# A change to a kernel

A Trainium2 kernel in raw Bass. Each change is traced through the code before it is run; then its result is given, and at the end why.

## The inputs

From the reference program:

~~~python
D_MODEL = 1024
BATCH = 1
SEQ = 512
DEPTH = 1
HEAD_DIM = 64
N_HEADS_SB = 8
N_HEADS_FOX = 8
D_SB = N_HEADS_SB * HEAD_DIM
D_FOX = N_HEADS_FOX * HEAD_DIM
D_MIX = D_SB + D_FOX
D_IN = 3 * D_SB + 3 * D_FOX + N_HEADS_FOX
D_FF = 2816
D_PLE = 256
BLOCK_Q = 128
EPS = 1e-6
FFN_RES_WEIGHT = 0.5
FORGET_BIAS_INIT = 3.0
kernel_name = "hybrid_stickbreak_fox_macaron_block"
_drawn_inputs = setup_inputs
def setup_inputs(seed: int = 0) -> dict:
    key = jax.random.key(seed)
    ks = iter(jax.random.split(key, 32))
    def dense(shape, fan_in):
        return jax.random.normal(next(ks), (DEPTH,) + shape, jnp.float32) * (fan_in ** -0.5)
    def gain(dim):
        return 1.0 + 0.02 * jax.random.normal(next(ks), (DEPTH, dim), jnp.float32)
    inp = {}
    inp["x"] = jax.random.normal(next(ks), (BATCH, SEQ, D_MODEL), jnp.float32)
    inp["p"] = jax.random.normal(next(ks), (DEPTH, BATCH, SEQ, D_PLE), jnp.float32)
    inp["ffn1_pre_g"] = gain(D_MODEL)
    inp["ffn1_w_gate"] = dense((D_MODEL, D_FF), D_MODEL)
    inp["ffn1_w_up"] = dense((D_MODEL, D_FF), D_MODEL)
    inp["ffn1_w_down"] = dense((D_FF, D_MODEL), D_FF)
    inp["ffn1_post_g"] = gain(D_MODEL)
    inp["mix_pre_g"] = gain(D_MODEL)
    inp["w_in"] = dense((D_MODEL, D_IN), D_MODEL)
    inp["b_forget"] = FORGET_BIAS_INIT + 0.5 * jax.random.normal(next(ks), (DEPTH, N_HEADS_FOX), jnp.float32)
    inp["sb_group_g"] = gain(D_SB)
    inp["fox_group_g"] = gain(D_FOX)
    inp["w_out"] = dense((D_MIX, D_MODEL), D_MIX)
    inp["mix_post_g"] = gain(D_MODEL)
    inp["ffn2_pre_g"] = gain(D_MODEL)
    inp["ffn2_w_gate"] = dense((D_MODEL, D_FF), D_MODEL)
    inp["ffn2_w_up"] = dense((D_MODEL, D_FF), D_MODEL)
    inp["ffn2_w_down"] = dense((D_FF, D_MODEL), D_FF)
    inp["ffn2_post_g"] = gain(D_MODEL)
    inp["ple_pre_g"] = gain(D_MODEL)
    inp["w_ple_gate"] = dense((D_MODEL, D_MODEL), D_MODEL)
    inp["w_ple_proj"] = dense((D_PLE, D_MODEL), D_PLE)
    inp["ple_post_g"] = gain(D_MODEL)
    return inp
def setup_inputs(seed=0):
    import zlib
    import numpy as np
    out = dict(_drawn_inputs(seed))
    spreads = {}
    factors = {'ffn1_pre_g': 3.938,
     'ffn1_post_g': 5.565,
     'mix_pre_g': 3.333,
     'sb_group_g': 23.919,
     'fox_group_g': 24.442,
     'mix_post_g': 12.32,
     'ffn2_pre_g': 24.019,
     'ffn2_post_g': 37.685,
     'ple_pre_g': 33.9,
     'ple_post_g': 24.111}
    for name, (base, spread) in spreads.items():
        noise = np.random.default_rng([zlib.crc32(name.encode()), seed]).standard_normal(out[name].shape)
        drawn = base * np.exp(spread * noise) if base else spread * noise
        out[name] = __import__('jax').numpy.asarray(drawn.astype(out[name].dtype))
    for name, factor in factors.items():
        out[name] = (out[name] * factor).astype(out[name].dtype)
    return out
~~~

## The kernel

This version passes the check below. Parts that the changes do not touch are left out, as marked.

~~~python
import concourse.bass as bass
from concourse import mybir
from contextlib import ExitStack
P = 128
SEQ = 512
D = 1024
DC = D // P
FF = 2816
FC = FF // P
HEADS = 8
HD = 64
TILES = HEADS // 2
# ... lines 13 to 21 left out
    GAIN_AT[_name] = GAIN_ROWS
    GAIN_ROWS += _rows
SLOTS = 4
STEP_UNITS = 8
STEPS = FC // 2
UP_UNITS = STEPS * STEP_UNITS
DOWN_UNITS = 2 * FC
TILE_UNITS = 12
PARTS = DC
PAIR_UNITS = 3
OUT_UNITS = PARTS + PAIR_UNITS * (DC // 2)
EARLY = 6
FIRST_AHEAD = [(), (), (), (), (0,), (1,), (2, 3), (4, 5)]
TAIL_STEPS = 2
BODY_STEPS = STEPS - TAIL_STEPS
TAIL_UNITS = 4 * TAIL_STEPS
PLE_UNITS = 20
U_UP = [0, UP_UNITS + DOWN_UNITS + TILES * TILE_UNITS + OUT_UNITS]
U_DOWN = [u + UP_UNITS for u in U_UP]
U_MIX = U_DOWN[0] + DOWN_UNITS
U_OUT = U_MIX + TILES * TILE_UNITS
U_PAIR = U_OUT + PARTS
UNITS = U_DOWN[1] + DOWN_UNITS
MIX_PAIRS = [(0, 1), (2, 5), (3, 4)]
MIX_FIRST = [(0, 0), (0, 1), (1, 0), (1, 1), (0, 2), (1, 2), (2, 0), (2, 1), (3, 0), (2, 2), (3, 2), (3, 1)]
MIX_BANK = [5, 6, 7, 0, 1, 4]
Z_AT = {0: (0, 0, 512), 1: (1, 0, 384), 3: (1, 384, 128), 2: (2, 0, 256)}
Z_BANKS = [[0], [1, 3], [2]]
Z_W = [512, 512, 256]
Z_COLS = sum(Z_W)
PART_BANKS = [[(4, 7), (4,), (1,)], [(7,), (4, 0), (1,)]]
PART_AT = [[(0, 1), (2,), (3,)], [(4,), (5, 6), (7,)]]
L_AT = {3: (0, 0, 512), 2: (1, 0, 384), 0: (1, 384, 128), 1: (2, 0, 256)}
PROJ_BANK = [5, 6, 7, 4] * 2
GATE_BANK = [4, 5, 6, 7] * 2
XT_BANK = [1, 2, 3, 0] * 2
LAST_COLS = [slice(0, 256), slice(256, 512)]
LAST_BANK = 4
N_FFN1_PRE, N_FFN1_POST, N_MIX_PRE, N_SB, N_FOX, N_MIX_POST, N_FFN2_PRE, N_FFN2_POST, N_PLE_PRE = range(9)
SQ_AT = [0, 8, 16, 24, 28, 32, 40, 48, 56, 64]
def build(nc, t, out):
    f32, f32r = mybir.dt.float32, mybir.dt.float32r
    ALU, ACT, AX = mybir.AluOpType, mybir.ActivationFunctionType, mybir.AxisListType.X
    MUL, ADD, SUB, MAX, MIN = ALU.mult, ALU.add, ALU.subtract, ALU.max, ALU.min
    def ds(start, size):
        return bass.ds(start, size)
    with ExitStack() as ctx:
        def sb(name, shape, dt=f32):
            return ctx.enter_context(nc.sbuf_tensor(name, shape, dt))
        def sem(name):
            return ctx.enter_context(nc.semaphore(name))
        def plain(ap):
            return ap.bitcast(f32)
        xT = sb("xT", [P, DC, SEQ])
        xg = sb("xg", [P, 2, DC, SEQ], f32r)
        big = sb("big", [P, 2 * FC, SEQ], f32r)
        w_raw = sb("w_raw", [P, SLOTS, 4 * P])
        w_r = sb("w_r", [P, 2, SLOTS, 4 * P], f32r)
        scratch = sb("scratch", [P, 6912])
        acc = sb("acc", [P, 2, SEQ])
        sq = sb("sq", [P, 2, SEQ])
        rms = sb("rms", [P, 2, SEQ])
# ... lines 84 to 101 left out
        o_sq = rms[:, 1, :]
        wf_r = [big[:, 30:32, :], big[:, 32:34, :]]
        oT = [big[:, 18:26, :], big[:, 26:34, :]]
        wide = big[:, 34:44, :].rearrange("p r n -> p (r n)").rearrange("p (i n) -> p i n", n=Z_COLS)
        sp_r = [wide[:, i, :] for i in range(2)]
        pt_r = [wide[:, 2 + i, :] for i in range(2)]
        w_ple = [big[:, 0:PLE_UNITS, :], big[:, FC:FC + PLE_UNITS, :]]
        pT_r = [xg[:, i, DC - 2:DC, :] for i in range(2)]
        gu = [scratch[:, i * SEQ:(i + 1) * SEQ] for i in range(4)]
        y_low = scratch[:, 2048:4096].rearrange("p (c n) -> p c n", n=SEQ)
        ple_raw = gu[0:2]
        sig = gu
        g_post = scratch[:, 2048:3072]
        p_in = scratch[:, 5120:6144].rearrange("p (b n) -> p b n", n=D_PLE)
        pT = [scratch[:, 4096 + i * SEQ:4096 + (i + 1) * SEQ] for i in range(2)]
        e_tok = [w_raw[:, i, :] for i in range(TB)] + [scratch[:, 4096 + i * SEQ:4096 + (i + 1) * SEQ] for i in range(TB)]
        y_sb = scratch[:, 2560:6656].rearrange("p (c n) -> p c n", n=SEQ)
        x_in = scratch[:, 2560:6656].rearrange("p (b n) -> p b n", n=D)
        hold = scratch[:, 0:3072].rearrange("p (c n) -> p c n", n=SEQ)
        el = scratch[:, 3072:4352]
        spf = scratch[:, 4352:5632]
        pr = scratch[:, 5632:6912]
        wf_raw = scratch[:, 6656:6720].rearrange("p (k n) -> p k n", n=HEADS)
        gains_in = scratch[0:GAIN_ROWS, 1536:1536 + P]
        const_in = scratch[:, 0:5 * P].rearrange("p (i n) -> p i n", n=P)
        scan_ones = el[0:HEADS, 0:SEQ]
        fz, fa, fl = (spf[0:HEADS, 0:SEQ], spf[0:HEADS, SEQ:2 * SEQ], pr[0:HEADS, 0:SEQ])
        bank = [ctx.enter_context(nc.psum_tensor(f"bank{i}", [P, SEQ], f32)) for i in range(8)]
        Z, O_BANK, G_BANK, L_BANKS, T_BANK = bank[0:3], bank[3], bank[4], [bank[5], bank[6]], bank[7]
        gains_loaded, b_loaded, wf_loaded, p_loaded = map(sem, ("gains_loaded", "b_loaded", "wf_loaded", "p_loaded"))
        first_gains_loaded = sem("first_gains_loaded")
        x_loaded = [sem(f"x_loaded{i}") for i in range(2)]
        raw_loaded = [sem(f"raw_loaded{i}") for i in range(SLOTS)]
        raw_loaded_2nd = [sem(f"raw_loaded_2nd{i}") for i in range(SLOTS)]
        w_hi, w_lo, w_used = sem("w_hi"), sem("w_lo"), sem("w_used")
        zeroed, consts, const_hi = sem("zeroed"), sem("consts"), sem("const_hi")
        gains_t, gains_ready, x_t = sem("gains_t"), sem("gains_ready"), sem("x_t")
        x_ready, xg_hi, xg_lo = sem("x_ready"), sem("xg_hi"), sem("xg_lo")
        squared, acc_zero, added, summed, ln_done, rms_ready = map(sem, (
            "squared", "acc_zero", "added", "summed", "ln_done", "rms_ready"))
        gate_out, up_out, silu_done, h_f, h_hi_s, h_lo_s = map(sem, (
            "gate_out", "up_out", "silu_done", "h_full", "h_hi", "h_lo"))
        y_done, y_copied, y_scaled = sem("y_done"), sem("y_copied"), sem("y_scaled")
        pad_zero = sem("pad_zero")
        wf_zero, wf_hi, wf_lo, f_done, f_step, f_act, f4_ready = map(sem, (
            "wf_zero", "wf_hi", "wf_lo", "f_done", "f_step", "f_act", "f4_ready"))
        hold_ready, qk_hi, qk_lo, v_t, v_hi, v_lo = map(sem, (
            "hold_ready", "qk_hi", "qk_lo", "v_t", "v_hi", "v_lo"))
        z_done, absz, exp_z, lnz, sp_full, sp_hi, sp_lo, tri_done, a_exp, a_hi, a_lo = map(sem, (
            "z_done", "absz", "exp_z", "lnz", "sp_full", "sp_hi", "sp_lo", "tri_done", "a_exp", "a_hi", "a_lo"))
        l_done, neg_max, p_exp, rcp, p_scaled, pt_done, pt_hi, pt_lo = map(sem, (
            "l_done", "neg_max", "p_exp", "rcp", "p_scaled", "pt_done", "pt_hi", "pt_lo"))
        o_done, o_added, o_hi, o_out = sem("o_done"), sem("o_added"), sem("o_hi"), sem("o_out")
        o_half, k_doubled = sem("o_half"), sem("k_doubled")
        fx_doubled = [sem(f"fx_doubled{hh}") for hh in range(2)]
        part_hi, part_lo = sem("part_hi"), sem("part_lo")
        fox_done, y_half, y_out = sem("fox_done"), sem("y_half"), sem("y_out")
        p_t, p_copied, p_hi, p_lo = sem("p_t"), sem("p_copied"), sem("p_hi"), sem("p_lo")
# ... lines 160 to 170 left out
        def _(sp):
# ... lines 172 to 261 left out
            def double_fx(tile):
# ... lines 263 to 265 left out
                for hh in range(2):
                    hd = 2 * tile + hh
# ... lines 268 to 271 left out
                    sp.dma_start(plain(q_aug[hh][first:first + 2, :]), plain(f4[hd:hd + 33:32, :])).then_inc(fx_doubled[hh], 16)
                    sp.dma_start(plain(k_aug[hh][first + 32:first + 34, :]),
                                 plain(f4[64 + hd:64 + hd + 33:32, :])).then_inc(fx_doubled[hh], 16)
            for tile in range(1, TILES):
# ... lines 276 to 284 left out
            for r in range(PARTS):
                if r == 6:
                    double_k(TILES - 1)
                load_unit(U_OUT + r, r % SLOTS, w_out[:, 0:TILES - 1, P * r:P * (r + 1)], TILES - 1, (TILES - 1) * P)
            double_fx(TILES - 1)
            for i in range(DC // 2):
                u = U_PAIR + PAIR_UNITS * i
                c = slice(2 * P * i, 2 * P * (i + 1))
                load_unit(u, u % SLOTS, w_out[:, TILES - 1:TILES, c], 1, 2 * P)
                for q in range(2):
                    load_unit(u + 1 + q, (u + 1 + q) % SLOTS, w_out[:, TILES + 2 * q:TILES + 2 * q + 2, c], 2)
# ... lines 296 to 366 left out
        def v_source(kind):
            return (T_BANK, O_BANK)[kind][:, :].rearrange("p (s h d) -> p s h d", s=TB, h=2)
        @block.scalar
        def _(act):
            def split_hi(u, slot, after=None):
                if after is not None:
# ... lines 373 to 477 left out
            def qk_split(tile, kind):
                first = isinstance(tile, int) and tile == 0
                act.wait_ge(hold_ready, (2, 4)[kind] if first else 6 * tile + 3 * kind + 2)
# ... lines 481 to 484 left out
            def v_split(tile, kind):
                act.wait_ge(v_t, 2 * tile + kind + 1)
                act.activation(v_r[kind][:, :, :, 0, :], v_source(kind), ACT.Copy).then_inc(v_hi, 1)
            def mixer_start():
                for j in range(EARLY, 9):
                    ahead(U_MIX, 0, TILE_UNITS, j)
                    if j == EARLY:
                        act.wait_ge(wf_zero, 2)
                        act.wait_ge(wf_loaded, 16)
                        act.activation(wf_r[0].rearrange("p a (k n) -> p (a k) n", n=P)[:, :, 0:HEADS], wf_raw,
                                       ACT.Copy).then_inc(wf_hi, 1)
                factor(N_MIX_PRE, 0, bank[2], D)
                qk_split(0, 0)
                act.wait_ge(f4_ready, 1)
                act.wait_ge(b_loaded, 16)
                act.activation(fa, fz, ACT.Abs, bias=b_col[:, :]).then_inc(f_act, 1)
                act.wait_ge(f_act, 1)
                act.activation(fa, fa, ACT.Exp, scale=-1.0).then_inc(f_act, 1)
                act.wait_ge(f_act, 2)
                act.activation(fa, fa, ACT.Ln, bias=1.0).then_inc(f_act, 1)
                ahead(U_MIX, 0, TILE_UNITS, 9)
                act.wait_ge(f_step, 4)
                act.activation(f4[0:HEADS, :], fl, ACT.Copy).then_inc(f_act, 1)
                act.wait_ge(f_act, 4)
                act.activation(f4[64:64 + HEADS, :], plain(f4[0:HEADS, :]), ACT.Copy, scale=-1.0).then_inc(f_act, 1)
                qk_split(0, 1)
# ... lines 511 to 517 stand in the diff
                    hd = 2 * j + hh
                    def unit(x):
                        if more:
                            ahead(U_MIX + TILE_UNITS, j, TILE_UNITS, 6 * hh + x)
                        elif x % 2 == 0:
                            for r, b in zip(PART_AT[hh][x // 2], PART_BANKS[hh][x // 2]):
                                act.wait_ge(w_used, U_OUT + r + 1)
                                act.activation(xg[:, 0, r, :], bank[b][:, :], ACT.Copy).then_inc(part_hi, 1)
                                ahead(U_OUT, 0, 0, r)
                    for b in range(3):
                        e = el[:, 512 * b:512 * b + Z_W[b]]
                        act.wait_ge(z_done, 3 * hd + b + 1)
                        act.activation(e, Z[b][:, 0:Z_W[b]], ACT.Abs).then_inc(absz, 1)
                        act.wait_ge(absz, 3 * hd + b + 1)
                        act.activation(e, e, ACT.Exp, scale=-1.0).then_inc(exp_z, 1)
                        act.wait_ge(exp_z, 3 * hd + b + 1)
                        act.activation(e, e, ACT.Ln, bias=1.0).then_inc(lnz, 1)
                    for b in range(3):
# ... lines 536 to 543 stand in the diff
                        first = 512 * lb + at
                        act.wait_ge(neg_max, 4 * hd + (1, 3, 3, 4)[i])
                        act.activation(pr[:, first:first + w], src, ACT.Exp, bias=stat[:, 0, b:b + 1],
# ... lines 547 to 552 stand in the diff
                    for b in range(3):
                        c = slice(512 * b, 512 * b + Z_W[b])
                        act.activation(el[:, c], Z[b][:, 0:Z_W[b]], ACT.Exp).then_inc(a_exp, 1)
                        act.wait_ge(a_exp, 3 * hd + b + 2)
                        act.activation(sp_r[0][:, c], el[:, c], ACT.Copy).then_inc(a_hi, 1)
                    softmax_exp(3, 1)
                    unit(2)
                    unit(3)
                    if hh == 1 and more:
                        qk_split(j + 1, 0)
                    def out_copy(kind):
                        act.wait_ge(o_done, 2 * hd + kind + 2)
                        act.activation(o_sum[halves[hh], kind, :], O_BANK[halves[0], :], ACT.Copy).then_inc(o_half, 1)
                    def out_hi(kind, gain):
                        if hh == 0:
                            return
                        act.wait_ge(o_added, 2 * hd + kind + 2)
                        g = gains[:, ds(GAIN_AT[gain] + j, 1)]
                        act.activation(oT[0][:, ds(j + 4 * kind, 1), :], o_sum[:, kind, :].unsqueeze(1), ACT.Copy,
                                       scale=g).then_inc(o_hi, 1)
                        act.wait_ge(added, SQ_AT[N_SB] + 2 * j + kind)
                        act.activation(o_sq, o_sum[:, kind, :], ACT.Square).then_inc(squared, 1)
                    out_copy(0)
                    for b in range(3):
                        c = slice(512 * b, 512 * b + Z_W[b])
                        act.wait_ge(pt_done, 3 * hd + b + 1)
                        act.activation(pt_r[0][:, c], (T_BANK, L_BANKS[1], L_BANKS[0])[b][:, 0:Z_W[b]],
# ... lines 580 to 587 stand in the diff
                    out_copy(1)
                    out_hi(1, "fox_group_g")
            act.wait_ge(consts, CONSTS)
            act.activation(const_r[:, :, :], const_in, ACT.Copy).then_inc(const_hi, 1)
            act.wait_ge(gains_ready, 1)
            def early(base, stride):
                def between(k):
                    if k >= 2:
                        ahead(base, 0, stride, k - 2)
                return between
            def first_units(k):
                if k < SLOTS:
                    split_hi(k, k)
                for j in FIRST_AHEAD[k]:
                    ahead(U_UP[0], 0, STEP_UNITS, j)
            prep(0, N_FFN1_PRE, "ffn1_pre_g", None, first_units)
            up(0, bank[7])
            down(0)
            prep(1, N_MIX_PRE, "mix_pre_g", U_DOWN[0], early(U_MIX, TILE_UNITS))
            mixer_start()
            act.sem_inc(a_exp, 1)
            with act.Fori(0, TILES - 1) as j:
                mixer_tile(j, True)
            mixer_tile(TILES - 1, False)
            for i in range(DC // 2):
                base = U_PAIR + PAIR_UNITS * i
                ahead(base, 0, 0, 0)
# ... lines 615 to 678 left out
        def _(dve):
# ... lines 680 to 692 left out
            def add(n_zero, at, slot=0, src=None, par=0):
# ... lines 694 to 697 left out
                dve.tensor_tensor(acc[:, slot, :], acc[:, slot, :], sq[:, par, :] if src is None else src, ADD).then_inc(added, 1)
# ... lines 699 to 794 left out
            def hold_tile_column(c, src):
                scale = HD ** -0.5 if c in (0, 3) else 1.0
                dve.scalar_tensor_tensor(hold[:, c, :], src, scale, rms[:, 0, :], MUL, MUL).then_inc(hold_ready, 1)
# ... lines 798 to 806 left out
            def v_split(tile, kind):
                dve.wait_ge(v_hi, 2 * tile + kind + 1)
                dve.tensor_tensor(v_r[kind][:, :, :, 1, :], v_source(kind), plain(v_r[kind][:, :, :, 0, :]),
                                  SUB).then_inc(v_lo, 1)
            def mixer_start():
# ... lines 812 to 815 left out
                        cols = [w.rearrange("p a (k n) -> p (a k) n", n=P)[:, :, 0:HEADS] for w in wf_r]
                        dve.tensor_tensor(cols[1], wf_raw, plain(cols[0]), SUB).then_inc(wf_lo, 1)
                dve.memset(scan_ones, 1.0).then_inc(f_step, 1)
                dve.wait_ge(rms_ready, N_MIX_PRE + 1)
                dve.memset(acc[:, 0, :], 0.0).then_inc(acc_zero, 1)
                dve.memset(acc[:, 1, :], 0.0).then_inc(acc_zero, 1)
                def hold_pair(cp):
                    dve.wait_ge(w_used, U_MIX + MIX_FIRST.index((3, cp)) + 1)
                    for c in MIX_PAIRS[cp]:
                        hold_tile_column(c, bank[MIX_BANK[c]][:, :])
                hold_pair(0)
                qk_split(0, 0)
                dve.wait_ge(f_done, 1)
                dve.tensor_tensor(fz, bank[3][0:HEADS, :], rms[0:HEADS, 0, :], MUL).then_inc(f4_ready, 1)
                dve.wait_ge(f4_ready, 1)
                dve.wait_ge(f_act, 3)
                dve.tensor_scalar(fz, fz, b_col[:, :], 0.0, ADD, MIN).then_inc(f_step, 1)
                dve.wait_ge(f_step, 2)
                dve.tensor_tensor(fz, fz, fa, SUB).then_inc(f_step, 1)
                dve.wait_ge(f_step, 3)
                dve.tensor_tensor_scan(fl, scan_ones, fz, 0.0, MUL, ADD).then_inc(f_step, 1)
                hold_pair(2)
                dve.wait_ge(f_act, 4)
                dve.wait_ge(f_step, 4)
                dve.tensor_tensor(f4[32:32 + HEADS, :], fl, plain(f4[0:HEADS, :]), SUB).then_inc(f_step, 1)
                ahead(U_MIX, 0, TILE_UNITS, 9)
# ... lines 842 to 848 stand in the diff
                    hd = 2 * j + hh
                    def unit(x):
                        if more:
                            ahead(U_MIX + TILE_UNITS, j, TILE_UNITS, 6 * hh + x)
                        elif x % 2 == 0:
                            for r, b in zip(PART_AT[hh][x // 2], PART_BANKS[hh][x // 2]):
                                dve.wait_ge(part_hi, r + 1)
                                dve.tensor_tensor(xg[:, 1, r, :], bank[b][:, :], plain(xg[:, 0, r, :]), SUB).then_inc(part_lo, 1)
                                ahead(U_OUT, 0, 0, r)
                    def project_out(g):
                        if more:
                            dve.wait_ge(w_used, U_MIX + TILE_UNITS + 6 * hh + 2 * g + 2 + TILE_UNITS * j)
                            hold_tile_column(3 * hh + g, G_BANK[:, :])
                    for b in range(3):
                        c = slice(512 * b, 512 * b + Z_W[b])
                        dve.wait_ge(lnz, 3 * hd + b + 1)
                        dve.scalar_tensor_tensor(spf[:, c], Z[b][:, 0:Z_W[b]], 0.0, el[:, c], MAX, ADD).then_inc(sp_full, 1)
                    for b in range(3):
# ... lines 867 to 874 stand in the diff
                    project_out(0)
                    dve.wait_ge(l_done, 3 * hd + 1)
                    softmax_max(3)
                    dve.wait_ge(l_done, 3 * hd + 2)
                    softmax_max(2)
                    softmax_max(0)
                    def normalise(i, b):
                        lb, at, w = L_AT[b]
                        c = slice(512 * lb + at, 512 * lb + at + w)
                        dve.wait_ge(p_exp, 4 * hd + i + 1)
# ... lines 885 to 890 stand in the diff
                    unit(1)
                    dve.wait_ge(l_done, 3 * hd + 3)
                    softmax_max(1)
                    for b in range(3):
                        c = slice(512 * b, 512 * b + Z_W[b])
                        dve.wait_ge(a_hi, 3 * hd + b + 1)
                        dve.tensor_tensor(sp_r[1][:, c], el[:, c], plain(sp_r[0][:, c]), SUB).then_inc(a_lo, 1)
                    normalise(3, 1)
                    unit(2)
                    project_out(1)
                    unit(3)
                    if hh == 1 and more:
                        qk_split(j + 1, 0)
                    def out_sum(kind):
                        dve.wait_ge(o_half, 2 * hd + kind + 1)
                        dve.tensor_tensor(o_sum[halves[hh], kind, :], O_BANK[halves[1], :], o_sum[halves[hh], kind, :],
                                          ADD).then_inc(o_added, 1)
                    def out_lo(kind, gain):
                        if hh == 0:
                            return
                        dve.wait_ge(o_hi, 2 * j + kind + 1)
                        dve.scalar_tensor_tensor(oT[1][:, ds(j + 4 * kind, 1), :].squeeze(1), o_sum[:, kind, :],
                                                 gains[:, ds(GAIN_AT[gain] + j, 1)],
                                                 plain(oT[0][:, ds(j + 4 * kind, 1), :].squeeze(1)), MUL, SUB).then_inc(o_out, 1)
                        add(N_FOX + 1, SQ_AT[N_SB] + 2 * j + kind, slot=kind, src=o_sq)
                    out_sum(0)
                    for b in range(3):
                        c = slice(512 * b, 512 * b + Z_W[b])
                        dve.wait_ge(pt_hi, 3 * hd + b + 1)
                        dve.tensor_tensor(pt_r[1][:, c], (T_BANK, L_BANKS[1], L_BANKS[0])[b][:, 0:Z_W[b]],
# ... lines 921 to 928 stand in the diff
                        qk_split(j + 1, 1)
                    out_sum(1)
                    out_lo(1, "fox_group_g")
            first = GAINS[0][1]
            dve.wait_ge(gains_t, 1)
            dve.tensor_copy(gains[:, 0:first], bank[7][:, 0:first]).then_inc(gains_ready, 1)
            for k in range(DC + 1):
                if k < DC:
                    dve.wait_ge(x_t, k + 1)
                    dve.tensor_copy(xT[:, k, :], bank[k][:, :]).then_inc(x_ready, 1)
                if k:
                    low(0, k - 1, "ffn1_pre_g")
                    if k - 1 < SLOTS:
                        lo_of(k, k - 1)
                    for j in FIRST_AHEAD[k - 1]:
                        ahead(U_UP[0], 0, STEP_UNITS, j)
            dve.wait_ge(gains_t, 2)
            dve.tensor_copy(gains[:, first:GAIN_ROWS], bank[4][:, first:GAIN_ROWS]).then_inc(gains_ready, 1)
            dve.wait_ge(gains_ready, 2)
            for name in ("ffn1_post_g", "ffn2_post_g"):
                post = gains[:, GAIN_AT[name]:GAIN_AT[name] + DC]
                dve.tensor_scalar(post, post, 0.5, None, MUL).then_inc(gains_ready, 1)
            up(0)
            down(0)
            into_x(1, N_FFN1_POST, "ffn1_post_g", lambda m: y_low[:, m, :] if m < 4 else bank[m - 4][:, :],
                   "mix_pre_g", early(U_MIX, TILE_UNITS))
            mixer_start()
            dve.sem_inc(o_added, 1)
            with dve.Fori(0, TILES - 1) as j:
                mixer_tile(j, True)
            mixer_tile(TILES - 1, False)
# ... lines 960 to 1043 left out
        def _(pe):
# ... lines 1045 to 1145 left out
            def mixer_start():
                started = set()
                pe.wait_ge(y_copied, 4)
                for j, (kp, cp) in enumerate(MIX_FIRST):
                    pe.wait_ge(w_lo, U_MIX + j + 1)
                    for kk in range(2):
                        k = 2 * kp + kk
                        if j == 0 and k == 0:
                            started.update((0, 1))
                            first_blocks(DC, [bank[MIX_BANK[c]][:, :] for c in range(2)], U_MIX % SLOTS, [0, P])
                            continue
                        pe.wait_ge(xg_lo, DC + k + 1)
                        for cc in range(2):
                            c = MIX_PAIRS[cp][cc]
                            if c not in started:
                                started.add(c)
                                if MIX_BANK[c] == 4:
                                    pe.wait_ge(ln_done, N_FFN1_POST + 1)
                                if MIX_BANK[c] < 4:
                                    pe.wait_ge(x_ready, DC + MIX_BANK[c] + 5)
                            last = blocks(bank[MIX_BANK[c]][:, :], (U_MIX + j) % SLOTS, 256 * kk + P * cc,
                                          xg[:, 0, k, :], xg[:, 1, k, :], k == 0, k == DC - 1)
                    last.then_inc(w_used, 1)
                    if j == 8:
                        sum_rows(N_MIX_PRE, bank[2])
                        pe.wait_ge(xg_lo, 2 * DC)
                        pe.wait_ge(wf_lo, 1)
                        wf = [w.rearrange("p a (k n) -> p (a k) n", n=P) for w in wf_r]
                        for k in range(DC):
                            last = product(bank[3][:, :], wf[0][:, k, :], wf[1][:, k, :], xg[:, 0, k, :], xg[:, 1, k, :],
# ... lines 1176 to 1183 stand in the diff
                    last = pe.transpose(b[:, s * P:(s + 1) * P], hold[:, c, s * P:(s + 1) * P], ident[:, :])
                last.then_inc(v_t, 1)
            def mixer_tile(j, more):
                for hh in range(2):
                    hd = 2 * j + hh
                    def project(g, halves=(0, 1)):
                        if not more:
                            return
                        for kh in halves:
                            x = 6 * hh + 2 * g + kh
                            pe.wait_ge(w_lo, U_MIX + TILE_UNITS + x + 1 + TILE_UNITS * j)
                            if kh == 0:
                                pe.wait_ge(hold_ready, 6 + 3 * hh + g + 6 * j)
                            for kk in range(4):
                                k = 4 * kh + kk
                                last = blocks(G_BANK[:, :], x % SLOTS, P * kk, xg[:, 0, k, :], xg[:, 1, k, :],
                                              k == 0, k == DC - 1)
                            last.then_inc(w_used, 1)
                    def parts(x):
                        if more:
                            return
                        for r, b in zip(PART_AT[hh][x], PART_BANKS[hh][x]):
                            pe.wait_ge(w_lo, U_OUT + r + 1)
                            if b == 7:
                                pe.wait_ge(v_lo, 2 * TILES - 1)
                            if b == 0:
                                pe.wait_ge(a_exp, 3 * hd + 2)
                            if b == 4 and r:
                                pe.wait_ge(part_lo, r - 1)
                            for k in range(TILES - 1):
                                last = blocks(bank[b][:, :], (U_OUT + r) % SLOTS, P * k, oT[0][:, k, :], oT[1][:, k, :],
                                              k == 0, k == TILES - 2)
                            last.then_inc(w_used, 1)
                    pe.wait_ge(k_doubled, 32 * j + 32)
                    pe.wait_ge(qk_lo, 8 * j + 2 + 2 * hh)
                    pe.wait_ge(a_exp, 3 * hd + 1)
                    if not more and hh == 1:
                        pe.wait_ge(part_lo, PART_AT[1][0][0])
                    for b in range(3):
                        for c in Z_BANKS[b]:
                            _, at, w = Z_AT[c]
                            dst = Z[b][:, at:at + w]
                            for k in (k_twice, k_low):
                                pe.matmul(dst, k[hh][:, c * P:(c + 1) * P], q_both[hh][:, c * P:SEQ],
                                          start=at == 0 and k is k_twice, stop=False, skip_group_check=True)
                            last = pe.matmul(Z[b][:, at:at + P], ident_r, mask_sb, start=False, stop=True, skip_group_check=True)
                        last.then_inc(z_done, 1)
                    def logits(b):
                        lb, at, w = L_AT[b]
                        lbank = L_BANKS[lb % 2]
                        dst = lbank[:, at:at + w]
                        pe.matmul(dst, qf_both[hh][:, b * P:(b + 1) * P], kf_twice[hh][:, 0:w], start=at == 0, stop=False,
                                  skip_group_check=True)
                        pe.matmul(dst, q_aug[hh][:, b * P:(b + 1) * P], k_aug[hh][:, 0:w], start=False, stop=False,
                                  skip_group_check=True)
                        return pe.matmul(lbank[:, at + b * P:at + (b + 1) * P], ident_r, mask_fx, start=False, stop=True,
                                         skip_group_check=True)
                    def first_logits():
                        pe.wait_ge(qk_lo, 8 * j + 6 + 2 * hh)
                        pe.wait_ge(fx_doubled[hh], 64 * j + 64)
# ... lines 1244 to 1259 stand in the diff
                        for jc in range(c, TB):
                            jb, jat, jw = Z_AT[jc]
                            off = at + (jc - c) * P
                            lhs = tri_r if jc == c else full_r
                            for part in range(2):
                                last = pe.matmul(Z[b][:, off:off + jw], lhs, sp_r[part][:, 512 * jb + jat:512 * jb + jat + jw],
                                                 start=False, stop=(jc == TB - 1 and part == 1), skip_group_check=True)
                    last.then_inc(tri_done, 1)
                    pe.wait_ge(p_exp, 4 * hd + 1)
                    logits(1).then_inc(l_done, 1)
                    project(1)
                    parts(1)
                    def weigh(kind, a):
                        for c in range(TB):
                            b, at, w = Z_AT[c]
                            first = 512 * b + at
                            v = v_cols[kind][:, (2 * c + hh) * P:(2 * c + hh + 1) * P]
                            for part in range(2):
                                last = pe.matmul(O_BANK[:, c * P:SEQ], v, a[part][:, first:first + w], start=c == 0 and part == 0,
                                                 stop=c == TB - 1 and part == 1, skip_group_check=True)
                        last.then_inc(o_done, 1)
                    pe.wait_ge(a_lo, 3 * hd + 3)
                    pe.wait_ge(o_added, 2 * hd + 1)
                    if hh == 0:
                        pe.wait_ge(v_lo, 2 * j + 2)
                    weigh(0, sp_r)
                    pe.wait_ge(p_scaled, 4 * hd + 4)
                    if not more:
                        pe.wait_ge(part_lo, PART_AT[hh][0][-1] + 1)
                    for b in range(3):
                        tbank = (T_BANK, L_BANKS[1], L_BANKS[0])[b]
                        for c in Z_BANKS[b]:
                            _, at, w = Z_AT[c]
                            for q in range(c, TB):
                                lb, lat, _ = L_AT[q]
                                first = 512 * lb + lat + c * P
                                last = pe.transpose(tbank[:, at + (q - c) * P:at + (q - c + 1) * P],
                                                    pr[:, first:first + P], ident[:, :])
# ... lines 1298 to 1307 stand in the diff
            pe.wait_ge(consts, CONSTS)
            pe.wait_ge(first_gains_loaded, 16)
            rows = GAINS[0][1]
            pe.transpose(bank[7][:, 0:rows], gains_in[0:rows, :], ident[0:rows, 0:rows]).then_inc(gains_t, 1)
            x_in_transpose(0)
            pe.wait_ge(const_hi, 1)
            up(0, 0)
            down(0)
            pe.wait_ge(pad_zero, 10)
            mixer_start()
            pe.sem_inc(o_done, 1)
            with pe.Fori(0, TILES - 1) as j:
                mixer_tile(j, True)
            mixer_tile(TILES - 1, False)
            pe.wait_ge(part_lo, PARTS)
            for i in range(DC // 2):
                base = U_PAIR + PAIR_UNITS * i
                banks = bank[4 * (i % 2):4 * (i % 2) + 4]
                if i == 0:
                    pe.wait_ge(o_out, 2 * TILES - 1)
                if i == 1:
                    pe.wait_ge(ln_done, N_FOX + 1)
                if i >= 2:
                    pe.wait_ge(y_out, 2 * i - 2)
                pe.wait_ge(w_lo, base + 1)
                for a in range(2):
# ... lines 1334 to 1336 left out
                    last = blocks(banks[a][:, :], base % SLOTS, P * a, oT[0][:, TILES - 1, :], oT[1][:, TILES - 1, :],
                                  False, True)
                last.then_inc(w_used, 1)
                if i == 0:
                    pe.wait_ge(o_out, 2 * TILES)
                for q in range(2):
                    pe.wait_ge(w_lo, base + 2 + q)
                    for a, kk in ((0, 0), (0, 1), (1, 0), (1, 1)):
                        k = 2 * q + kk
                        last = blocks(banks[2 + a][:, :], (base + 1 + q) % SLOTS, 2 * P * kk + P * a,
                                      oT[0][:, TILES + k, :], oT[1][:, TILES + k, :], k == 0, k == TILES - 1)
                        if a == 0 and k == TILES - 1:
# ... lines 1349 to 1425 left out
~~~

## The check

Each version is built for the chip and then run in the instruction-level simulator with its race detector on. The run must end, and the outputs must be finite and agree with the reference within bounds. A version can fail by a data race, a semaphore race, a deadlock, NaN or inf, wrong values, a read of memory that it has not written, or a refusal by the build. The simulator fills memory that was never written with NaN and refuses most reads of bytes that still belong to an earlier tile. The race detector takes semaphore waits and drains, with what follows from them, as order. Queue order serves between TensorE's matmuls and transposes, except in the row-tile case below; on another engine it does not order a compute instruction's write after an earlier compute instruction's read, whatever the distance. It also counts as data races, when nothing orders them, two engines on one PSUM bank and 32-partition quadrant, reads included; two matmuls from different row tiles of one tiling mode into one bank and quadrant; and two Pool instructions in which different Q7 cores both read or both write the same 16 partitions, the cores being counted from each operand's start partition. A wait on an engine's compute instruction covers its earlier compute instructions. Most reads of SBUF or PSUM bytes last written under another tensor's name are refused, padding included.

## Change 1, to the kernel above

~~~diff
--- before.py
+++ after.py
@@ -511,7 +511,6 @@
                 act.wait_ge(f_step, 5)
                 act.activation(f4[96:96 + HEADS, :], plain(f4[32:32 + HEADS, :]), ACT.Copy, scale=-1.0).then_inc(f_act, 1)
                 ahead(U_MIX, 0, TILE_UNITS, 10)
-                v_split(0, 0)
                 ahead(U_MIX, 0, TILE_UNITS, 11)
             def mixer_tile(j, more):
                 for hh in range(2):
@@ -536,8 +535,6 @@
                         c = slice(512 * b, 512 * b + Z_W[b])
                         act.wait_ge(sp_full, 3 * hd + b + 1)
                         act.activation(sp_r[0][:, c], spf[:, c], ACT.Copy).then_inc(sp_hi, 1)
-                    if hh == 0:
-                        v_split(j, 1)
                     def softmax_exp(i, b):
                         lb, at, w = L_AT[b]
                         src = L_BANKS[lb % 2][:, at:at + w]
@@ -547,6 +544,9 @@
                                        accum_out=stat[:, 1, b:b + 1]).then_inc(p_exp, 1)
                     for i, b in enumerate((3, 2, 0)):
                         softmax_exp(i, b)
+                    if hh == 0:
+                        v_split(j, 0)
+                        v_split(j, 1)
                     unit(0)
                     unit(1)
                     act.wait_ge(tri_done, hd + 1)
@@ -580,8 +580,6 @@
                                        ACT.Copy).then_inc(pt_hi, 1)
                     out_hi(0, "sb_group_g")
                     unit(4)
-                    if hh == 1 and more:
-                        v_split(j + 1, 0)
                     unit(5)
                     if hh == 1 and more:
                         qk_split(j + 1, 1)
@@ -842,7 +840,6 @@
                 hold_pair(1)
                 qk_split(0, 1)
                 ahead(U_MIX, 0, TILE_UNITS, 10)
-                v_split(0, 0)
                 ahead(U_MIX, 0, TILE_UNITS, 11)
             def mixer_tile(j, more):
                 for hh in range(2):
@@ -867,8 +864,6 @@
                         c = slice(512 * b, 512 * b + Z_W[b])
                         dve.wait_ge(sp_hi, 3 * hd + b + 1)
                         dve.tensor_tensor(sp_r[1][:, c], spf[:, c], plain(sp_r[0][:, c]), SUB).then_inc(sp_lo, 1)
-                    if hh == 0:
-                        v_split(j, 1)
                     def softmax_max(b):
                         lb, at, w = L_AT[b]
                         dve.reduce_max(stat[:, 0, b:b + 1], L_BANKS[lb % 2][:, at:at + w], AX, negate=True).then_inc(neg_max, 1)
@@ -885,6 +880,9 @@
                         dve.reciprocal(stat[:, 2, b:b + 1], stat[:, 1, b:b + 1]).then_inc(rcp, 1)
                         dve.wait_ge(rcp, 4 * hd + i + 1)
                         dve.tensor_scalar(pr[:, c], pr[:, c], stat[:, 2, b:b + 1], None, MUL).then_inc(p_scaled, 1)
+                    if hh == 0:
+                        v_split(j, 0)
+                        v_split(j, 1)
                     for i, b in enumerate((3, 2, 0)):
                         normalise(i, b)
                     unit(0)
@@ -921,8 +919,6 @@
                                           plain(pt_r[0][:, c]), SUB).then_inc(pt_lo, 1)
                     out_lo(0, "sb_group_g")
                     unit(4)
-                    if hh == 1 and more:
-                        v_split(j + 1, 0)
                     project_out(2)
                     unit(5)
                     if hh == 1 and more:
@@ -1176,8 +1172,7 @@
                                            k == 0, k == DC - 1)
                         last.then_inc(f_done, 1)
                 pe.wait_ge(f4_ready, 1)
-                pe.wait_ge(hold_ready, 5)
-                v_transpose(0)
+                pe.wait_ge(hold_ready, 4)
             def v_transpose(kind):
                 c, b = ((2, T_BANK), (5, O_BANK))[kind]
                 for s in range(TB):
@@ -1244,16 +1239,17 @@
                         logits(3).then_inc(l_done, 1)
                         logits(2)
                         logits(0).then_inc(l_done, 1)
-                    if not more:
+                    if not more and hh == 1:
+                        first_logits()
+                    project(0)
+                    parts(0)
+                    if more or hh == 0:
                         first_logits()
                     if hh == 0:
                         pe.wait_ge(hold_ready, 6 * j + 6)
                         pe.wait_ge(o_added, 2 * hd + 1)
+                        v_transpose(0)
                         v_transpose(1)
-                    project(0)
-                    parts(0)
-                    if more:
-                        first_logits()
                     pe.wait_ge(sp_lo, 3 * hd + 3)
                     for c in range(TB):
                         b, at, w = Z_AT[c]
@@ -1298,10 +1294,6 @@
                         last.then_inc(pt_done, 1)
                     project(2)
                     parts(2)
-                    if hh == 1 and more:
-                        pe.wait_ge(pt_lo, 3 * hd + 1)
-                        pe.wait_ge(hold_ready, 6 * j + 9)
-                        v_transpose(0)
                     pe.wait_ge(pt_lo, 3 * hd + 3)
                     pe.wait_ge(o_added, 2 * hd + 2)
                     weigh(1, pt_r)
~~~

### Trace

1. The diff, hunk by hunk.
- ACT `mixer_start`: `v_split(0, 0)` is removed (`v_t` wait, read of bank 7, write of `v_r[0]`, `v_hi`).
- ACT `mixer_tile`, after the `sp_hi` loop: `v_split(j, 1)` is removed.
- ACT, after the three `softmax_exp` calls: at `hh == 0`, `v_split(j, 0)` and `v_split(j, 1)` are added.
- ACT, end of `hh == 1`: `v_split(j + 1, 0)` is removed.
- DVE: the same four moves (`v_lo`). The new pair sits after the `softmax_max` calls and before `normalise`.
- PE `mixer_start`: `hold_ready` wait goes 5 to 4, and `v_transpose(0)` is removed (bank 7, `v_t`).
- PE `mixer_tile`: `first_logits()` comes first only for the last tile's `hh == 1`. Otherwise `project(0)`, `parts(0)`, `first_logits()` run, then at `hh == 0` the waits and `v_transpose(0)`, `v_transpose(1)`.
- PE end of `hh == 1`: the `pt_lo` 3*hd+1 and `hold_ready` 6j+9 waits and `v_transpose(0)` are removed.

2. Counts of `v_t`, `v_hi`, `v_lo`. ACT waits `v_t >= 2 * tile + kind + 1`. Tile 0 now transposes kinds 0 and 1, so `v_t` becomes 1, 2, and the splits wait for 1 and 2. Tile 1 gives 3, 4 and tile 2 gives 5, 6. Each tile's head 0 waits `v_lo` 2j+2 before `weigh(0, sp_r)`: 2, 4, 6. The numbers match through tile 2.

3. Does the lowered wait, `hold_ready` 4, uncover a bank in tile 0? DVE runs `hold_pair(0)`, `(2)`, `(1)`, so columns 0, 1, 3, 4 are read at count 4. Their banks are 5, 6, 0, 1. Column 2 (bank 7) is count 5 and column 5 (bank 4) is count 6. Z matmuls use banks 0 to 2 and logits banks 5 and 6. `project(0)` into bank 4 waits `hold_ready` 6+0+0+0 = 6. The transposes into bank 7 wait `6 * j + 6` = 6. Bank 3 was read into `fz` by DVE, and `pe.wait_ge(f4_ready, 1)` remains. All of these are ordered.

4. Does `v_transpose(0)` in tiles 1 and 2 write bank 7 over readers of the previous tile? Its last readers are the `pt_r` copies of head 2j-1, block 0. PE passed `pe.wait_ge(pt_lo, 3 * hd + 3)` there before `weigh(1, pt_r)`, which covers the DVE subtraction, and that waits for `pt_hi`. Bank 3 is held by `o_added` 2*hd+1: for tile 1, hd = 2, value 5, being the initial 1 plus two sums for each of two heads. Both are closed.

5. Could the new splits overwrite `v_r` while PE still reads it? `v_r[0]` is last read by `weigh(0)` of the previous tile's head 1, and ACT's `out_copy(0)` there waits `o_done` 2*hd+2. `v_r[1]` is covered by `out_copy(1)`, 2*hd+3. DVE writes its half after `v_hi`. The placement of `v_r` itself is in left-out lines, but neither name nor shape changes.

6. Does `hold` column 2 or 5 get replaced too soon? `project_out(2)` of `hh == 0` overwrites column 2 on DVE after `v_split(j, 0)` waited `v_hi`, hence `v_t`. Column 5 is rewritten only at `hh == 1`. `hold_ready` 6j+6 covers both columns before the transposes. No hazard here.

7. Is there a cycle in tiles 0 to 2? PE at `hh == 0` runs Z, `project(0)`, `first_logits()`, then the transposes. ACT needs `neg_max` 4hd+1 and 4hd+3 before its splits. DVE gives them after `project_out(0)` and `l_done` 3hd+1, 3hd+2, all from PE lines ahead of the transposes. The transposes wait for nothing from this head's softmax. DVE's splits then need only `v_hi`. `normalise` needs `p_exp`, which ACT issued before its splits. PE's later `p_exp` 4hd+1 is also met. The loop tiles run through.

8. Do bank 7 and bank 3 collide across engines inside the head? Next writers are `weigh(0)` to bank 3 and the `pt` transposes to bank 7. Both stand after `v_lo` 2j+2, which follows both DVE reads, and those follow the ACT reads. Ordered.

9. The last tile, j = 3, `more` False, `hh == 0`, hd = 6. After Z, `if not more and hh == 1` is false and `project(0)` returns. Then `parts(0)` zips `PART_AT[0][0]` = (0, 1) with `PART_BANKS[0][0]` = (4, 7). For r = 0, bank 4, it waits only for `w_lo`. For r = 1, b = 7, it meets `pe.wait_ge(v_lo, 2 * TILES - 1)`, which is 7.

10. Who brings `v_lo` to 7? After tiles 0 to 2 it stands at 6 (step 2). The seventh increment is DVE's `v_split(3, 0)`, which waits `v_hi` 7. ACT's `v_split(3, 0)` waits `v_t` 7. The seventh `v_t` comes from `v_transpose(0)` in tile 3, now placed after `parts(0)` on the same PE queue. Formerly it ran at the end of tile 2, and the splits with `j + 1` ended there too. The changed hunks leave the wait in `parts` untouched.

11. Could another increment help? Printed increments of `v_lo` occur only in DVE `v_split`, and only kinds 0 and 1 at `hh == 0` call it. `mixer_tile` has no left-out ranges, so none holds another call.

12. The other engines in that state. ACT stops even before its splits: `softmax_exp(0, 3)` waits `neg_max` 25. DVE waits `l_done` 19, because `first_logits()` also moved behind `parts(0)`. PE sits on `v_lo` 7. That is a closed circle independent of timing.

13. Weighing. Tiles 0 to 2 show no race in the printed lines, since steps 3 to 8 close each reused bank and buffer. The last tile's PE wait for `v_lo` 7 precedes, on its own queue, the transpose that value depends on. This is certain on every schedule, so the forecast is a deadlock in tile 3, head 0.

Verdict before the run: it deadlocks (chance of passing: 2 in 100).

### Result

The version failed with a data race.

~~~text
PsumBankConflict: PSUM bank conflict (core 0): PE WRITE(bank4) and the earlier DVE READ(bank4) both use PSUM bank 4, partitions 0-31, and nothing orders them: the earlier instruction is DVE instruction #569 and engine PE is only synchronized with DVE instructions through #565.
Prior Instruction I-2814 : DVE TensorScalarPtr wait:S[w_used]>=R[DVE_tmp_2719] out=[dt.float32@scratch_set+2560:[[6912, 128], [1, 512]]] in=[dt.float32@bank4_set:[[512, 128], [1, 512]], 1, dt.float32@rms_set:[[1024, 128], [1, 512]]] op0=AluOpType.mult reverse0=False op1=AluOpType.mult reverse1=False apply_transpose=False is_tensor_scalar_addr=False is_scalar_tensor_tensor=True is_tensor_tensor_scan=False negate_second_output=False  update:S[hold_ready]++1
Current Instruction I-5285 :  PE Matmult wait:S[w_lo]>=181 out=[dt.float32@bank4_set:[[512, 128], [1, 512]]] in=[dt.float32r@big_set+9216:[[22528, 128], [1, 512]], dt.float32r@w_r_set:[[4096, 128], [1, 128]]] start_tensor_calc=True stop_tensor_calc=False tile_size=(128, 128) tile_position=(0, 0) 
~~~

## Trying a fix

The read, scratch+2560 (`hold` column 5 = 2560/512), is `project_out(2)` of tile 2, head 1, the 24th `hold_ready`. The write waits `w_lo` 181; `U_OUT` = 132+48 = 180, so it is `parts(0)`, r = 0, bank 4, in tile 3, head 0. DVE #565 is all that PE knows; the read is #569. The wait `hold_ready` 6*3+6 = 24 stood before `parts(0)`; the change moved it behind. Step 9 noticed that only `w_lo` guards r = 0, but missed the race; steps 9-12's deadlock on `v_lo` 7 is a second fault from the same move. A repair must put that wait, `first_logits()` and the transposes ahead of `parts(0)`. Moving `parts(0)` last does all three; another `hold_ready` wait would leave the deadlock.

~~~diff
--- before.py
+++ after.py
@@ -1240,10 +1240,6 @@
                         logits(2)
                         logits(0).then_inc(l_done, 1)
-                    if not more and hh == 1:
-                        first_logits()
                     project(0)
-                    parts(0)
-                    if more or hh == 0:
-                        first_logits()
+                    first_logits()
                     if hh == 0:
                         pe.wait_ge(hold_ready, 6 * j + 6)
@@ -1251,4 +1247,5 @@
                         v_transpose(0)
                         v_transpose(1)
+                    parts(0)
                     pe.wait_ge(sp_lo, 3 * hd + 3)
                     for c in range(TB):
~~~

`project` returns in the last tile and `parts` in the others, so loop tiles keep the changed order. In tile 3, head 0, `hold_ready` 24 now precedes the bank 4 write. `first_logits()` feeds `neg_max` and both transposes feed `v_t` 7 and 8, so `v_lo` 7 arrives without `parts(0)`. Head 1 is unchanged and no count moves. The remaining risk is a later fault in tile 3 that the early stop hid, likely small. Chance of passing: 90 in 100.

The patched version passed the check.

The patch cures both faults, by the simulated check; the patched version was not run on a chip. The pass confirms that the order holds, not that each moved line is needed. "must put that wait, `first_logits()` and the transposes ahead of `parts(0)`" is false: for r = 0 the wait alone is enough, and r = 1 needs `first_logits()` and `v_transpose(0)` ahead of it, but not `v_transpose(1)`. Given up: `parts(0)` ahead of `first_logits()` in tile 3, head 0.

## Why change 1 failed

The rule, from the check, is that two engines on one PSUM bank and quadrant need an order. Before the change, `pe.wait_ge(hold_ready, 6 * j + 6)` gave it. A second rule: on one queue, a wait cannot be met through an instruction behind it.

A chip is exposed: the Trainium skill's PSUM page says colliding accesses are not arbitrated and reads go wrong, and this write could replace column 5 before its copy. Whether the two would overlap in time is not run; the circle behind it would hang the chip anyway.

The trace in hindsight. Step 9 is true in what it says but stops short. It noted "For r = 0, bank 4, it waits only for `w_lo`" and went on to r = 1 without asking who last read bank 4, which is `G_BANK`. For bank 4, step 3 used the `hold_ready` guard only in tile 0's `project(0)`; the last tile skips that guard through `if not more: return`. Listing the waits that moved behind `parts(0)` would have shown 24 missing. Step 13's claim that each reused bank was closed covered tiles 0 to 2, not the step from tile 2 to tile 3.

The deadlock of steps 9 to 12 holds in the printed code, but r = 0 comes first on PE's queue, so the race is reported first.

To carry over. When a wait moves past a call, list each PSUM bank and buffer that the call touches, in the last trip too, and find what still orders it after the earlier accesses there. After finding a hang, still check the accesses that can run before it, on every queue.
